# A change to a kernel

A Trainium2 kernel in raw Bass. Each change is traced through the code before it is run; then its result is given, and at the end why.

## The inputs

From the reference program:

~~~python
D_MODEL = 2048
BATCH = 1
SEQ = 256
DEPTH = 1
N_Q_HEADS = 16
N_KV_HEADS = 4
HEAD_DIM = 64
WINDOW = 128
ATTN_BLOCK = 128
N_BUCKETS = 32
MAX_DISTANCE = 128
GLA_HEADS = 4
GLA_DK = D_MODEL // 2 // GLA_HEADS
GLA_DV = D_MODEL // GLA_HEADS
GLA_LOWRANK = 16
GLA_NORMALIZER = 16.0
GLA_CHUNK = 64
D_FF = 5632
CONV_WIDTH = 3
EPS = 1e-6
NEG_INF = -1e30
ATTN_Q_W = N_Q_HEADS * HEAD_DIM
ATTN_KV_W = N_KV_HEADS * HEAD_DIM
GLA_K_W = GLA_HEADS * GLA_DK
GLA_V_W = GLA_HEADS * GLA_DV
IN_SPLITS = (ATTN_Q_W, ATTN_KV_W, ATTN_KV_W, GLA_K_W, GLA_K_W, GLA_V_W, GLA_V_W, GLA_LOWRANK, D_MODEL, D_MODEL)
D_IN = sum(IN_SPLITS)
kernel_name = "hybrid_swa_sink_gla_convffn_adaln"
_drawn_inputs = setup_inputs
def setup_inputs(seed: int = 0) -> dict:
    key = jax.random.key(seed)
    ks = jax.random.split(key, 24)
    f32 = jnp.float32
    L, D = DEPTH, D_MODEL
    def nrm(k, shape, scale):
        return jax.random.normal(k, shape, f32) * scale
    return {
        "x": nrm(ks[0], (BATCH, SEQ, D), 1.0),
        "c": nrm(ks[1], (BATCH, D), 1.0),
        "rel_bias_table": nrm(ks[2], (N_BUCKETS, N_Q_HEADS), 0.5),
        "w_ada": nrm(ks[3], (L, D, 6 * D), D ** -0.5),
        "b_ada": nrm(ks[4], (L, 6 * D), 0.02),
        "norm1_gain": 1.0 + nrm(ks[5], (L, D), 0.02),
        "w_in": nrm(ks[6], (L, D, D_IN), D ** -0.5),
        "q_norm_gain": 1.0 + nrm(ks[7], (L, HEAD_DIM), 0.02),
        "k_norm_gain": 1.0 + nrm(ks[8], (L, HEAD_DIM), 0.02),
        "attn_sinks": nrm(ks[9], (L, N_Q_HEADS), 0.5),
        "w_gk_up": nrm(ks[10], (L, GLA_LOWRANK, GLA_K_W), GLA_LOWRANK ** -0.5),
        "b_gk": nrm(ks[11], (L, GLA_K_W), 0.02),
        "gla_norm_gain": 1.0 + nrm(ks[12], (L, GLA_DV), 0.02),
        "w_branch_attn": nrm(ks[13], (L, ATTN_Q_W, D), ATTN_Q_W ** -0.5),
        "w_branch_gla": nrm(ks[14], (L, GLA_V_W, D), GLA_V_W ** -0.5),
        "w_out": nrm(ks[15], (L, D, D), D ** -0.5),
        "norm2_gain": 1.0 + nrm(ks[16], (L, D), 0.02),
        "w_ffn_up": nrm(ks[17], (L, D, 2 * D_FF), D ** -0.5),
        "ffn_conv_w": nrm(ks[18], (L, CONV_WIDTH, 2 * D_FF), CONV_WIDTH ** -0.5),
        "ffn_conv_b": nrm(ks[19], (L, 2 * D_FF), 0.02),
        "w_ffn_down": nrm(ks[20], (L, D_FF, D), D_FF ** -0.5),
    }
def setup_inputs(seed=0):
    import zlib
    import numpy as np
    out = dict(_drawn_inputs(seed))
    spreads = {}
    factors = {'norm1_gain': 5.208,
     'q_norm_gain': 8.0,
     'k_norm_gain': 8.0,
     'attn_sinks': 200.0,
     'b_gk': 8.0,
     'gla_norm_gain': 8.0,
     'norm2_gain': 14.109,
     'ffn_conv_b': 16.573,
     'rel_bias_table': 5.2}
    for name, (base, spread) in spreads.items():
        noise = np.random.default_rng([zlib.crc32(name.encode()), seed]).standard_normal(out[name].shape)
        drawn = base * np.exp(spread * noise) if base else spread * noise
        out[name] = __import__('jax').numpy.asarray(drawn.astype(out[name].dtype))
    for name, factor in factors.items():
        out[name] = (out[name] * factor).astype(out[name].dtype)
    return out
~~~

## The kernel

This version passes the check below. Parts that the changes do not touch are left out, as marked.

~~~python
from contextlib import ExitStack
import numpy as np
import concourse.bass as bass
from concourse import mybir
F32 = mybir.dt.float32
F32R = mybir.dt.float32r
ALU = mybir.AluOpType
ACT = mybir.ActivationFunctionType
AX = mybir.AxisListType
ds = bass.ds
P = 128
D = 2048
T = 256
KT = D // P
NB = 512
NT = NB // P
HQ, HKV, DH = 16, 4, 64
NBUCKETS, MAXDIST = 32, 128
GH, DK, DV, LR, CH = 4, 256, 512, 16, 64
FF = 5632
FT = FF // P
# ... lines 22 to 25 left out
C_AQ, C_AKV, C_GQ, C_GV, C_GR, C_GLR = 0, 1024, 1536, 3584, 5632, 7680
C_GA, C_GB = 7696, 9744
SLOTS = 4
AHEAD = 4
# ... lines 30 to 37 stand in the diff
U_MERGE = 120
MERGE_UNITS = 8 + 8 + 4 + 8
U_WOUT = U_MERGE + 4 * MERGE_UNITS
U_UP = U_WOUT + 32
UP_STEPS = FF // NB
# ... lines 43 to 50 stand in the diff
    return (np.arange(NBUCKETS)[:, None] == bucket[None, :]).astype(np.float32)
class Run:
    def __init__(self, base, i=None, per=0):
        self.base, self.i, self.per = base, i, per
    def at(self, k=0):
        return self.base + k if self.i is None else self.i * self.per + (self.base + k)
    def slot(self, k):
        return (self.base + k) % SLOTS
    def landed(self, k):
        n = 16 * ((self.base + k) // SLOTS + 1)
        return n if self.i is None else self.i * (16 * self.per // SLOTS) + n
    def shifted(self, k):
        return Run(self.base + k, self.i, self.per)
class Own:
    def __init__(self, eng, sem):
        self.eng, self.sem, self.n, self.i, self.per = eng, sem, 0, None, 0
# ... lines 67 to 75 left out
    def leave(self, turns):
        assert self.n - self.start == self.per, (self.n - self.start, self.per)
        self.n, self.i = self.start + turns * self.per, None
# ... lines 79 to 84 stand in the diff
    wo_u = wo[0].rearrange("(u k p) n -> u p k n", k=2, p=P)
    up_u = w_up[0].rearrange("(u k p) n -> u p k n", k=2, p=P)
    dn_u = w_dn[0].rearrange("(u k p) n -> u p k n", k=2, p=P)
# ... lines 88 to 91 left out
    def sb(name, at, shape, dt=F32):
        return nc.alloc_sbuf_tensor_at(name, shape, dt, offset=base + int(at * KB))
    h_hi = sb("h_hi", 0, [P, KT, T], F32R)
    h_lo = sb("h_lo", 16, [P, KT, T], F32R)
# ... lines 96 to 98 left out
    xT = sb("xT", 32, [P, KT, T])
    gv = sb("gv", 32, [P, GH, 2, DV])
    yg_lo = sb("yg_lo", 32, [P, KT, T], F32R)
# ... lines 102 to 107 stand in the diff
    gqk = sb("gqk", 80, [P, 2 * 8, T])
    m_hi = sb("m_hi", 80, [P, KT, T], F32R)
    vrows = sb("vrows", 96, [P, 5, P])
    lg = sb("lg", 96, [P, 8, T])
# ... lines 112 to 119 stand in the diff
    sq = sb("sq", 118, [P, NT, T])
    rstd = sb("rstd", 122, [P, NT, T])
    p1 = sb("p1", 118, [P, NT, 2 * P])
    p0 = sb("p0", 122, [P, NT, P])
    pt = sb("pt", 124, [P, 3, NB])
# ... lines 125 to 151 left out
    stage = sb("stage", 136, [P, SLOTS, 2, NB])
    w_hi = sb("w_hi", 152, [P, SLOTS, 2, NB], F32R)
    w_lo = sb("w_lo", 168, [P, SLOTS, 2, NB], F32R)
    ada = sb("ada", 184, [P, ADA_SLOTS, ADA_W])
    acc = sb("acc", 200, [P, ADA_W])
    acc_odd = sb("acc_odd", 99, [P, ADA_W])
# ... lines 158 to 163 left out
    vec = sb("vec", 205, [P, 5, P])
    def small(name, row, col, shape):
        return sb(name, 205 + (row * P + col) * 4 / KB, shape)
    a1, a2 = small("a1", 2, 88, [P, KT]), small("a2", 2, 104, [P, KT])
# ... lines 168 to 171 left out
    mod = small("mod", 4, 120, [P, 96])
# ... lines 173 to 175 left out
    at = sb("at", 115, [P, 384])
    ps = nc.alloc_psum_tensor("ps", [P, 2, NT, T], F32)
    b4 = nc.alloc_psum_tensor("b4", [P, NB], F32)
    b56 = nc.alloc_psum_tensor("b56", [P, NT, T], F32)
    b7 = nc.alloc_psum_tensor("b7", [P, NB], F32)
    ps_tok = ps[:].rearrange("p b j t -> p b (j t)").rearrange("p b (a n) -> p b a n", a=2)
    modp = b4[:, 0:ADA_COLS]
    hi_b4 = b4[:, T:2 * T]
    V_BADA = vec[:, 0, 0:96]
    V_G1 = vec[:, 0, 96:112]
# ... lines 186 to 191 left out
    with ExitStack() as ctx:
        def sem(name):
            return ctx.enter_context(nc.semaphore(name))
        stage_full = [sem(f"stage_full{i}") for i in range(SLOTS)]
        ada_full = [sem(f"ada_full{i}") for i in range(ADA_SLOTS)]
        hi_done = sem("hi_done")
        lo_done = sem("lo_done")
        used = sem("used")
        ps_free = [sem("ps_free0"), sem("ps_free1")]
        ada_done = sem("ada_done")
        mod_red = sem("mod_red")
        mod_ready = sem("mod_ready")
        acc_clear = sem("acc_clear")
        vec_in, x_in, misc_in = sem("vec_in"), sem("x_in"), sem("misc_in")
        consts, keep_ready = sem("consts"), sem("keep_ready")
        vec_tr, vec_ready = sem("vec_tr"), sem("vec_ready")
# ... lines 208 to 214 stand in the diff
        qk_sq, qk_sum, qk_rstd, k_ready, k_swapped = (
            sem("qk_sq"), sem("qk_sum"), sem("qk_rstd"), sem("k_ready"), sem("k_swapped"))
        scored, m_ready, exped, p_ready = sem("scored"), sem("m_ready"), sem("exped"), sem("p_ready")
# ... lines 218 to 237 left out
        def _(sp):
            def load(u, k, src):
                if u.base + k >= SLOTS:
                    sp.wait_ge(lo_done, u.at(k - SLOTS + 1))
                sp.dma_start(stage[:, u.slot(k)], src).then_inc(stage_full[u.slot(k)], 16)
            def load_ada(a, k, kt, col):
                if a.base + k >= ADA_SLOTS:
                    sp.wait_ge(ada_done, a.at(k - ADA_SLOTS + 1))
                src = ada_k[:, kt, col] if isinstance(kt, int) else ada_k[:, ds(kt, 1), col].rearrange("p k n -> p (k n)")
                sp.dma_start(ada[:, a.slot(k)], src).then_inc(ada_full[a.slot(k)], 16)
            def store(b):
                sp.wait_ge(outs_ready, b + 1)
                sp.dma_start(out_t[:, :, b * NB:(b + 1) * NB], outs[:, b % 2]).then_inc(stored, 16)
            def rows(dram, n):
                return dram.rearrange("(r f) -> r f", f=n)
            sp.dma_start(vrows[0:96, 0, :], rows(b_ada[0], P)).then_inc(vec_in, 16)
            sp.dma_start(vrows[96:112, 0, :], rows(g1[0], P)).then_inc(vec_in, 16)
            sp.dma_start(vrows[112:128, 0, :], rows(c[0], P)).then_inc(vec_in, 16)
            sp.dma_start(x_tok[:], x[0].rearrange("(t p) n -> p t n", p=P)).then_inc(x_in, 16)
            sp.dma_start(vrows[0:88, 1, :], rows(conv_b[0], P)).then_inc(vec_in, 16)
            sp.dma_start(vrows[88:104, 1, :], rows(g2[0], P)).then_inc(vec_in, 16)
            sp.dma_start(vrows[104:112, 1, :], rows(bgk[0], P)).then_inc(vec_in, 16)
            sp.dma_start(vrows[112:116, 1, :], rows(ggla[0], P)).then_inc(vec_in, 16)
            for half in range(2):
                cols = slice(half * DH, (half + 1) * DH)
                sp.dma_start(vrows[116:117, 1, cols], qg).then_inc(vec_in, 16)
                sp.dma_start(vrows[117:118, 1, cols], kg).then_inc(vec_in, 16)
            for tap in range(3):
                sp.dma_start(vrows[0:88, 2 + tap, :], rows(conv_w[0, tap], P)).then_inc(vec_in, 16)
            sp.dma_start(relt[:], rel).then_inc(misc_in, 16)
            sp.dma_start(hot[:], onehot).then_inc(misc_in, 16)
            sp.dma_start(snkrow[:], sinks).then_inc(misc_in, 16)
# ... lines 270 to 289 stand in the diff
                        u = Run(unit0 + 8 * b, i, 16)
                        a = Run(KT * chunk + 4 * b, i, 8)
                        for k in range(8):
                            load(u, k, views[k][:, :, ds(i * (2 * NB) + (col0 + b * NB), NB)])
                            if k >= 4:
                                load_ada(a, k - 4, i * 8 + (4 * b + k - 4), slice(chunk * ADA_W, (chunk + 1) * ADA_W))
            two_by_two(U_GQK, w_in_u, C_GQ, 4)
            two_by_two(U_GV, w_in_u, C_GV, 5)
            two_by_two(U_GR, w_in_u, C_GR, 6)
            with sp.Fori(1, 5) as i:
# ... lines 300 to 302 left out
                first = 0
# ... lines 304 to 312 left out
            sp.wait_ge(used, U_WOUT - 12)
            sp.dma_start(x1[:], xs).then_inc(x_back, 16)
# ... lines 315 to 326 left out
            sp.wait_ge(stored, 16 * 4)
        @block.gpsimd
        def _(pool):
# ... lines 330 to 332 left out
                                   pattern=[[-1, P]], channel_multiplier=1))
            own(pool.memset(ones[:], 1.0))
            own(pool.memset(halves[:], 0.0))
            own(pool.memset(halves[0:DH, 0:DH], 1.0))
# ... lines 337 to 343 stand in the diff
            pool.affine_select(out=bias[:, :, 0:P], in_=bias[:, :, 0:P], compare_op=ALU.is_gt, fill=MASKED,
                               base=0, pattern=[[0, HQ], [1, P]], channel_multiplier=-1).then_inc(bias_ready, 1)
            pool.wait_ge(bias_ready, 2)
# ... lines 347 to 370 left out
        def _(act):
            own = Own(act, act_own)
            def hi(u, k):
                act.wait_ge(stage_full[u.slot(k)], u.landed(k))
                if u.base + k >= SLOTS:
                    act.wait_ge(used, u.at(k - SLOTS + 1))
                act.activation(w_hi[:, u.slot(k)], stage[:, u.slot(k)], ACT.Copy).then_inc(hi_done, 1)
# ... lines 378 to 380 left out
            def results_out(b):
# ... lines 382 to 384 left out
                act.activation(outs[:, b % 2], b56[:].rearrange("p (a j) t -> p a (j t)", a=2), ACT.Copy).then_inc(outs_ready, 1)
            act.wait_ge(vec_ready, 1)
            act.activation(cact[:], V_C, ACT.Silu).then_inc(cact_ready, 1)
            for b in range(2):
                act.wait_ge(x_tr, 4 * (b + 1))
# ... lines 390 to 396 stand in the diff
            for k in range(4):
                hi(u, k)
            act.wait_ge(consts, 1)
            act.wait_ge(n1_sum, 1)
# ... lines 401 to 421 stand in the diff
                act.wait_ge(qk_sum, b + 1)
                rstd_of(rstd[:, 0:tiles], b56[:, 0:tiles], DH).then_inc(qk_rstd, 1)
            with act.Fori(0, 2) as i:
                for b in range(2):
                    u = Run(U_GQK + 8 * b, i, 16)
                    for k in range(AHEAD, 8 + AHEAD):
                        hi(u, k)
# ... lines 429 to 435 left out
            def probs_out(g):
                act.wait_ge(p_tr, g + 1)
                own(act.activation(pt[:, 0], b7[:], ACT.Copy))
                act.activation(pt[:, 1:3], b56[:], ACT.Copy).then_inc(pt_ready, 1)
            def attended_hi(g):
                act.wait_ge(pv_done, g + 1)
                act.activation(ya_hi[:, 2 * g:2 * g + 2].rearrange("p t (n q) -> p t n q", n=2),
                               b7[:].rearrange("p (n t q) -> p t n q", n=2, t=2), ACT.Copy).then_inc(yahi_done, 1)
            for g in range(4):
                u = Run(U_GV + 8 * g)
                hi(u, 4)
                if g == 0:
                    for m in range(8):
                        act.wait_ge(z_ps, m // 2 * 2 + 2)
                        zp = b56[:, m] if m < 4 else b7[:, (m - 4) * T:(m - 3) * T] if m < 6 else b56[:, m - 6]
                        act.activation(lg[:, m], zp, ACT.Identity, bias=V_BGK[:, m:m + 1]).then_inc(z_sb, 1)
# ... lines 452 to 457 left out
                act.activation(lnp[:], lnp[:], ACT.Ln, bias=1.0).then_inc(lnp_ready, 1)
# ... lines 459 to 480 left out
            for n in range(GH):
# ... lines 482 to 489 left out
                act.activation(at[CH:P, T + CH:T + P], b7[CH:P, T + CH:T + P], ACT.Copy).then_inc(at_sb, 1)
# ... lines 491 to 498 left out
                act.activation(osq[:], b56[:], ACT.Square).then_inc(osq_done, 1)
# ... lines 500 to 504 left out
                act.wait_ge(used, u.at(8))
                act.activation(sil[:], ps[:, (1 + n) % 2], ACT.Silu).then_inc(ps_free[(1 + n) % 2], 1)
                act.wait_ge(yt_ready, n + 1)
                act.activation(yg_hi[:, 4 * n:4 * n + 4], yt[:], ACT.Copy).then_inc(yghi_done, 1)
            with act.Fori(0, 4) as i:
                first = 0
                for b, (units, sig) in enumerate(((8, sig_a), (8, sig_b), (4, None), (8, None))):
# ... lines 512 to 514 left out
                    if sig is not None:
                        act.wait_ge(used, u.at(units))
                        act.activation(sig[:], ps[:, (1 + b) % 2], ACT.Sigmoid).then_inc(ps_free[(1 + b) % 2], 1)
                    first += units
                act.wait_ge(mrg_ready, i + 1)
                act.activation(m_hi[:, ds(i * 4, 4)], mrg[:], ACT.Copy).then_inc(mhi_done, 1)
            with act.Fori(0, 2) as i:
                for b in range(2):
# ... lines 523 to 525 left out
                    for half in range(2):
                        act.wait_ge(x1_done, i * 4 + (2 * b + half + 1))
                        act.activation(xsq2[:, 2 * half:2 * half + 2], x1[:, ds(i * 8 + (4 * b + 2 * half), 2)], ACT.Square).then_inc(x1sq_done, 1)
            act.wait_ge(n2_sum, 1)
            rstd_of(rs2[:], b7[:, 0:T], D).then_inc(n2_rstd, 1)
            for pair in range(8):
                act.wait_ge(h2f, pair + 1)
# ... lines 533 to 538 left out
            with act.Fori(0, UP_STEPS) as i:
                for b, cv in enumerate((cva, cvb)):
                    u = Run(U_UP + 8 * b, i, 16)
                    act.wait_ge(used, u.at(8))
                    for k in range(8):
                        if k < 2:
                            for j in (2 * k, 2 * k + 1):
                                col = i * NT + (b * FT + j)
                                act.activation(cv[:, j], ps[:, (1 + b) % 2, j], ACT.Identity,
                                               scale=vec[:, 4, ds(col, 1)], bias=vec[:, 1, ds(col, 1)]).then_inc(cv0, 1)
# ... lines 549 to 552 left out
                        if k == 4 and b == 1:
                            act.wait_ge(gf_done, i + 1)
                            act.activation(g_hi[:, ds(i * NT, NT)], cvb[:], ACT.Copy).then_inc(ghi_done, 1)
            for b in range(4):
                u = Run(U_DOWN + b * DOWN_UNITS)
                for k in range(8 + AHEAD if b == 0 else AHEAD, DOWN_UNITS + AHEAD):
                    if u.base + k < UNITS:
                        hi(u, k)
# ... lines 561 to 564 left out
        def _(dve):
            own = Own(dve, dve_own)
            TT, TS, STT = dve.tensor_tensor, dve.tensor_scalar, dve.scalar_tensor_tensor
            def lo(u, k):
                dve.wait_ge(hi_done, u.at(k + 1))
                TT(w_lo[:, u.slot(k)], stage[:, u.slot(k)], w_hi[:, u.slot(k)].bitcast(F32), ALU.subtract).then_inc(lo_done, 1)
            def times_c(a, k, kt, to=acc):
                dve.wait_ge(ada_full[a.slot(k)], a.landed(k))
                if a.base + k:
                    dve.wait_ge(ada_done, a.at(k))
                cc = cact[:, kt:kt + 1] if isinstance(kt, int) else cact[:, ds(kt, 1)]
                STT(out=to[:], in0=ada[:, a.slot(k)], scalar=cc, in1=to[:], op0=ALU.mult, op1=ALU.add).then_inc(ada_done, 1)
            def clear_acc():
# ... lines 578 to 584 stand in the diff
                for j in range(2):
                    kt = 2 * pair + j
                    f = STT(out=x_lo[:, kt], in0=xn(kt), scalar=shift(kt), in1=x_hi[:, kt].bitcast(F32), op0=ALU.add, op1=ALU.subtract)
                f.then_inc(ready, 1)
            dve.wait_ge(vec_tr, 5)
            own(dve.tensor_copy(vec[:, 0], b56[:, 0, 0:P]))
            dve.tensor_copy(vec[:, 1, 0:118], b56[:, 0, P:P + 118]).then_inc(vec_ready, 1)
            own(dve.tensor_copy(vec[:, 2, 0:88], b56[:, 1, 0:88]))
            own(dve.tensor_copy(vec[:, 3, 0:88], b56[:, 1, P:P + 88]))
            dve.tensor_copy(vec[:, 4, 0:88], b56[:, 2, 0:88]).then_inc(vec_ready, 1)
            clear_acc()
            own(dve.memset(acc_odd[:], 0.0))
            dve.wait_ge(x_tr, 16)
            dve.tensor_copy(xT[:, 8:10], b4[:].rearrange("p (a t) -> p a t", a=2)).then_inc(xT_dve, 1)
            dve.tensor_copy(xT[:, 10:14], b56[:]).then_inc(xT_dve, 1)
            dve.tensor_copy(xT[:, 14:16], b7[:].rearrange("p (a t) -> p a t", a=2)).then_inc(xT_dve, 1)
# ... lines 601 to 638 stand in the diff
                    STT(out=kT[:], in0=ps[:, 0, 0:2], scalar=V_KG, in1=rstd[:, 0:2], op0=ALU.mult, op1=ALU.mult).then_inc(k_ready, 1)
                    dve.tensor_copy(vt[:], ps[:, 0, 2:4]).then_inc(ps_free[0], 1)
                else:
                    dst = qT[:, 4 * (b - 1):4 * b]
# ... lines 643 to 648 stand in the diff
                    a = Run(KT * 4 + 4 * b, i, 8)
                    for k in range(AHEAD, 8 + AHEAD):
                        lo(u, k)
                        if k < 8:
                            times_c(a, k - 4, i * 8 + (4 * b + k - 4))
                    dve.wait_ge(used, u.at(8))
                    TS(gqk[:, ds(i * 8 + 4 * b, 4)], ps[:, (1 + b) % 2], 1.0, None, ALU.mult).then_inc(ps_free[(1 + b) % 2], 1)
# ... lines 656 to 658 left out
            def exponents(h):
# ... lines 660 to 665 left out
                TT(q3[:, :, 1:2], q3[:, :, 2:3], last[:, :, 1:2].broadcast_to([P, 2, 1, CH]), ALU.add).then_inc(gla_arg, 1)
            def decayed(h):
# ... lines 668 to 673 left out
                own(STT(out=qx[:, :, 0:2 * CH], in0=qv[:, :, 2 * CH:T], scalar=DK ** -0.5, in1=qx[:, :, 0:2 * CH], op0=ALU.mult, op1=ALU.mult))
                STT(out=qx[:, :, 2 * CH:3 * CH], in0=qv[:, :, 3 * CH:T], scalar=DK ** -0.5, in1=qx[:, :, 2 * CH:3 * CH], op0=ALU.mult, op1=ALU.mult).then_inc(gla_ready, 1)
            def attended_lo(g):
                dve.wait_ge(yahi_done, g + 1)
                TT(ya_lo[:, 2 * g:2 * g + 2].rearrange("p t (n q) -> p t n q", n=2),
                   b7[:].rearrange("p (n t q) -> p t n q", n=2, t=2),
                   ya_hi[:, 2 * g:2 * g + 2].rearrange("p t (n q) -> p t n q", n=2).bitcast(F32), ALU.subtract).then_inc(ya_ready, 1)
            for g in range(4):
                u = Run(U_GV + 8 * g)
                a = Run(KT * 5 + 4 * g)
                par = (1 + g) % 2
                lo(u, 4)
                times_c(a, 0, 4 * g)
                lo(u, 5)
                times_c(a, 1, 4 * g + 1)
                dve.wait_ge(lnp_ready, g + 1)
                dve.wait_ge(keep_ready, 1)
                own(STT(out=lg[:, 2 * g:2 * g + 2], in0=lg[:, 2 * g:2 * g + 2], scalar=0.0, in1=lnp[:], op0=ALU.min, op1=ALU.subtract))
                own(dve.tensor_tensor_scan(lg[:, 2 * g], keep[:], lg[:, 2 * g], 0.0, ALU.mult, ALU.add))
                dve.tensor_tensor_scan(lg[:, 2 * g + 1], keep[:], lg[:, 2 * g + 1], 0.0, ALU.mult, ALU.add).then_inc(lg_ready, 1)
                lo(u, 6)
                times_c(a, 2, 4 * g + 2)
                lo(u, 7)
# ... lines 697 to 699 left out
                dve.wait_ge(bias_ready, 2)
# ... lines 701 to 713 left out
                TT(esk[:], sink, mx[:], ALU.subtract).then_inc(m_ready, 1)
                lo(u, 8)
                times_c(a, 3, 4 * g + 3)
                lo(u, 9)
                lo(u, 10)
                dve.wait_ge(exped, g + 1)
                own(TT(rsum[:], rsum[:], esk[:], ALU.add))
                own(dve.reciprocal(rsum[:], rsum[:]))
                own(TT(p0[:], p0[:], rsum[:, 0].unsqueeze(2).broadcast_to([P, NT, P]), ALU.mult))
# ... lines 723 to 728 stand in the diff
            decayed(0)
            attended_lo(3)
            take_mod(5)
            for n in range(GH):
                par = (1 + n) % 2
                u = Run(U_GR + 8 * n)
                a = Run(KT * 6 + 4 * n)
                lo(u, 4)
                times_c(a, 0, 4 * n)
                lo(u, 5)
                times_c(a, 1, 4 * n + 1)
                if n < GH - 1:
                    dve.wait_ge(at_ps, n + 1)
                    exponents(n + 1)
                lo(u, 6)
                times_c(a, 2, 4 * n + 2)
                lo(u, 7)
                if n < GH - 1:
                    decayed(n + 1)
                lo(u, 8)
                times_c(a, 3, 4 * n + 3)
                lo(u, 9)
                lo(u, 10)
                dve.wait_ge(rsg_ready, n + 1)
                for j in range(NT):
                    f = STT(out=yt[:, j], in0=b56[:, j], scalar=V_GG[:, j:j + 1], in1=rsg[:], op0=ALU.mult, op1=ALU.mult)
                    own.note(f) if j < NT - 1 else own(f)
                lo(u, 11)
                dve.wait_ge(ps_free[par], 6 + n // 2 + n % 2)
                TT(yt[:], yt[:], sil[:], ALU.mult).then_inc(yt_ready, 1)
                dve.wait_ge(yghi_done, n + 1)
                TT(yg_lo[:, 4 * n:4 * n + 4], yt[:], yg_hi[:, 4 * n:4 * n + 4].bitcast(F32), ALU.subtract).then_inc(yg_ready, 1)
            take_mod(6)
            with dve.Fori(0, 4) as i:
                own.enter(i, 1)
                a = Run(KT * 7, i, KT)
                kt = 0
                first = 0
                for b, (units, extra) in enumerate(((8, (1, 1, 1, 2)), (8, (1, 1, 1, 2)), (4, ()), (8, (1, 2, 1, 2)))):
                    u = Run(U_MERGE + first, i, MERGE_UNITS)
                    par = (1 + b) % 2
                    for k in range(AHEAD, units + AHEAD):
                        lo(u, k)
                        for _ in range(extra[k - 4] if k < 8 and extra else 0):
                            times_c(a, kt, kt)
                            kt += 1
                    if b >= 2:
                        dve.wait_ge(used, u.at(units))
                        dve.wait_ge(ps_free[par], i * 2 + (6 + b))
                        if b == 2:
                            TT(mrg[:], ps[:, par], sig_a[:], ALU.mult).then_inc(ps_free[par], 1)
                        else:
                            TT(mrg2[:], ps[:, par], sig_b[:], ALU.mult).then_inc(ps_free[par], 1)
                            dve.wait_ge(ps_free[1], i * 2 + 9)
                            dve.wait_ge(ps_free[0], i * 2 + 10)
                            TT(mrg[:], mrg[:], mrg2[:], ALU.add).then_inc(mrg_ready, 1)
                            dve.wait_ge(mhi_done, i + 1)
                            TT(m_lo[:, ds(i * 4, 4)], mrg[:], m_hi[:, ds(i * 4, 4)].bitcast(F32), ALU.subtract).then_inc(m_done, 1)
                    first += units
                dve.wait_ge(mod_red, i + 8)
                TT(mod[:, ds(i * 8 + 56, 8)], modp, vec[:, 0, ds(i * 8 + 56, 8)], ALU.add).then_inc(mod_ready, 1)
# ... lines 790 to 793 left out
            dve.wait_ge(mod_ready, 11)
            with dve.Fori(0, 2) as i:
                own.enter(i, 2 * 1)
                for b in range(2):
# ... lines 798 to 804 left out
                    dve.wait_ge(used, u.at(8))
# ... lines 806 to 813 left out
                    TT(sqsum[:], sqsum[:], xsq2[:, 2:4], ALU.add).then_inc(ps_free[par], 1)
# ... lines 815 to 817 left out
            dve.wait_ge(mod_ready, 12)
# ... lines 819 to 822 left out
            for pair in range(8):
                if pair >= 2:
                    dve.wait_ge(h2_ready, pair - 1)
# ... lines 826 to 833 left out
            with dve.Fori(0, UP_STEPS) as i:
                own.enter(i, 2 * 7)
                for b, cv in enumerate((cva, cvb)):
                    par = (1 + b) % 2
                    u = Run(U_UP + 8 * b, i, 16)
                    for k in range(8):
                        lo(u, 8 + AHEAD + k)
                        if k < 2:
                            tiles = (2 * k, 2 * k + 1)
# ... lines 843 to 851 left out
                        if k == 3 and b == 1:
                            dve.wait_ge(ps_free[0], i + 19)
                            dve.wait_ge(sil_done, i + 1)
                            TT(cvb[:], cva[:], cvb[:], ALU.mult).then_inc(gf_done, 1)
                        if k == 5 and b == 1:
                            dve.wait_ge(ghi_done, i + 1)
                            TT(g_lo[:, ds(i * NT, NT)], cvb[:], g_hi[:, ds(i * NT, NT)].bitcast(F32), ALU.subtract).then_inc(g_ready, 1)
                own.leave(UP_STEPS)
            for b in range(4):
# ... lines 861 to 865 left out
                dve.wait_ge(used, u.at(DOWN_UNITS))
# ... lines 867 to 870 left out
                for j in range(NT):
                    kt = 4 * b + j
                    STT(out=ytmp[:, par, j], in0=ps[:, par, j], scalar=mod[:, 5 * KT + kt:5 * KT + kt + 1], in1=x1[:, kt], op0=ALU.mult, op1=ALU.add).then_inc(y_tile, 1)
        @block.tensor
        def _(pe):
            def mm(out, lhsT, rhs, start, stop=False):
                return pe.matmul(out, lhsT, rhs, start=start, stop=stop, skip_group_check=True)
            def unit(u, k, par, xh, xl, last, kind="feature"):
                pe.wait_ge(lo_done, u.at(k + 1))
                s = u.slot(k)
                for q in range(2):
                    kt = 2 * k + q
                    end = last and q == 1
                    if kind in ("feature", "keys+values"):
                        for j in range(NT if kind == "feature" else 2):
                            cols = slice(j * P, (j + 1) * P)
                            o = ps[:, par, j]
                            mm(o, w_hi[:, s, q, cols], xh[:, kt], kt == 0 and j % 2 == 0)
                            mm(o, w_hi[:, s, q, cols], xl[:, kt], False)
                            f = mm(o, w_lo[:, s, q, cols], xh[:, kt], False, end)
                    if kind == "keys+values":
                        for t in range(2):
                            o = ps[:, par, 2 + t]
                            tok = slice(t * P, (t + 1) * P)
                            mm(o, xh[:, kt, tok], w_hi[:, s, q, T:2 * T], kt == 0 and t == 0)
                            mm(o, xl[:, kt, tok], w_hi[:, s, q, T:2 * T], False)
                            f = mm(o, xh[:, kt, tok], w_lo[:, s, q, T:2 * T], False, end)
                    if kind == "token":
                        for t in range(2):
                            o = ps_tok[:, par, t]
                            tok = slice(t * P, (t + 1) * P)
                            mm(o, xh[:, kt, tok], w_hi[:, s, q], kt == 0)
                            mm(o, xl[:, kt, tok], w_hi[:, s, q], False)
                            f = mm(o, xh[:, kt, tok], w_lo[:, s, q], False, end)
                f.then_inc(used, 1)
            def free(par, n):
                pe.wait_ge(ps_free[par], n)
            def reduce_mod(chunk):
                pe.wait_ge(ada_done, (chunk + 1) * KT)
                if chunk:
                    pe.wait_ge(mod_ready, chunk)
                sums = acc_odd if chunk in (1, 3) else acc
                for j in range(ADA_COLS):
                    f = mm(b4[:, j:j + 1], sums[:, j * P:(j + 1) * P], ones[:, 0:1], True, True)
                f.then_inc(mod_red, 1)
# ... lines 916 to 921 left out
            for kt in range(KT):
# ... lines 923 to 930 left out
                if kt == 8:
                    pe.wait_ge(vec_ready, 2)
# ... lines 933 to 936 left out
            pe.wait_ge(xT_dve, 3)
            mm(b4[:, 16:32], ones[0:1, :], snkrow[:], True, True).then_inc(snk_ps, 1)
            for kt in range(KT):
                if kt % 4 == 0:
# ... lines 941 to 974 stand in the diff
                tok = slice(t * P, (t + 1) * P)
                o = b4[:, T + t * LR:T + (t + 1) * LR]
                for kt in range(KT):
                    mm(o, h_hi[:, kt, tok], wgl_hi[:, kt], kt == 0)
                    mm(o, h_lo[:, kt, tok], wgl_hi[:, kt], False)
                    f = mm(o, h_hi[:, kt, tok], wgl_lo[:, kt], False, kt == KT - 1)
            f.then_inc(glr_ps, 1)
            head_sums(2)
# ... lines 983 to 991 left out
            def scores(g):
                for t in range(NT):
                    half = t % 2
# ... lines 995 to 1019 left out
            pe.wait_ge(k_swapped, 32)
            for g in range(4):
# ... lines 1022 to 1024 left out
                for k in range(8):
                    unit(u, k, par, h_hi, h_lo, k == 7, "token")
                    if g == 0 and k == 0:
# ... lines 1028 to 1030 left out
                        for m in range(8):
# ... lines 1032 to 1034 left out
                            mm(zp, wgk_s[:, m * P:(m + 1) * P], glrT[:], True, True).then_inc(z_ps, 1)
# ... lines 1036 to 1039 left out
                    if k == 3:
                        if g:
                            pe.wait_ge(ya_ready, g)
                        else:
                            pe.wait_ge(z_sb, 8)
                            pe.wait_ge(mod_ready, 5)
# ... lines 1046 to 1050 left out
            with pe.Fori(0, 2) as i:
                for b in range(2):
# ... lines 1053 to 1079 left out
                    pe.wait_ge(mod_ready, 6)
# ... lines 1081 to 1088 left out
            with pe.Fori(0, 4) as i:
                first = 0
# ... lines 1091 to 1097 left out
                pe.wait_ge(ada_done, i * KT + 8 * KT)
                pe.wait_ge(mod_ready, i + 7)
# ... lines 1100 to 1159 left out
~~~

## The check

Each version is built for the chip and then run in the instruction-level simulator with its race detector on. The run must end, and the outputs must be finite and agree with the reference within bounds. A version can fail by a data race, a semaphore race, a deadlock, NaN or inf, wrong values, a read of memory that it has not written, or a refusal by the build. The simulator fills memory that was never written with NaN and refuses most reads of bytes that still belong to an earlier tile.

## Change 1, to the kernel above

~~~diff
--- before.py
+++ after.py
@@ -30,8 +30,7 @@
 ADA_SLOTS = 4
 ADA_W = 1024
 ADA_COLS = ADA_W // P
-U_AKV = 0
-U_AQ = 8
+U_AQ1 = 16
 U_GQK = 24
 U_GV = 56
 U_GR = 88
@@ -43,8 +42,10 @@
 U_DOWN = U_UP + 16 * UP_STEPS
 DOWN_UNITS = FT // 2
 UNITS = U_DOWN + 4 * DOWN_UNITS
+QK_STEPS = ((12, 16, 12), (16, 20, 16), (20, 28, 24))
+MOD_TILE = (0, 16, 8, 24, 32, 40, 48, 56, 64, 72, 80, 88)
 def one_hot_distances():
-    dist = (np.arange(2 * P - 1) - (P - 1)) % P
+    dist = (P - 1 - np.arange(3 * P - 1)) % P
     half = NBUCKETS // 2
     large = half + (np.log(np.maximum(dist, 1) / half) / np.log(MAXDIST / half) * (NBUCKETS - half)).astype(np.int64)
     bucket = np.where(dist < half, dist, np.minimum(large, NBUCKETS - 1))
@@ -79,6 +80,7 @@
 def layer(nc, x, c, rel, w_ada, b_ada, g1, w_in, qg, kg, sinks, wgk, bgk, ggla, wba, wbg, wo, g2,
           w_up, conv_w, conv_b, w_dn, onehot, out):
     xs = nc.dram_tensor("x_featuremajor", (P, KT, T), F32, kind="Internal").ap()
+    rel_dram = nc.dram_tensor("bias_by_distance", (HQ, 3 * P - 1), F32, kind="Internal").ap()
     w_in_u = w_in[0].rearrange("(u k p) n -> u p k n", k=2, p=P)
     wba_u = wba[0].rearrange("(u k p) n -> u p k n", k=2, p=P)
     wbg_u = wbg[0].rearrange("(u k p) n -> u p k n", k=2, p=P)
@@ -102,6 +104,7 @@
     bias = sb("bias", 48, [P, HQ, 2 * P])
     yg_hi = sb("yg_hi", 48, [P, KT, T], F32R)
     x_sq = sb("x_sq", 64, [P, KT, T])
+    xn = sb("xn", 64, [P, KT, T])
     ya_hi = sb("ya_hi", 64, [P, 8, T], F32R)
     ya_lo = sb("ya_lo", 72, [P, 8, T], F32R)
     x_tok = sb("x_tok", 80, [P, 2, D])
@@ -112,8 +115,9 @@
     sig_a = sb("sig_a", 96, [P, NT, T])
     sig_b = sb("sig_b", 100, [P, NT, T])
     qT = sb("qT", 104, [P, 8, T])
-    hot = sb("hot", 104, [NBUCKETS, 2 * P - 1])
-    relt = sb("relt", 105, [NBUCKETS, HQ])
+    hot = sb("hot", 104, [NBUCKETS, 3 * P - 1])
+    relt = sb("relt", 106, [NBUCKETS, HQ])
+    rel_rows = sb("rel_rows", 80, [HQ, 3 * P - 1])
     kT = sb("kT", 112, [P, 2, T])
     kS = sb("kS", 114, [P, 2, T])
     vt = sb("vt", 116, [P, 2, 2 * P])
@@ -208,7 +212,8 @@
         x_tr, xT_act, xT_dve, xs_out = sem("x_tr"), sem("xT_act"), sem("xT_dve"), sem("xs_out")
         xsq_done, n1_sum, n1_rstd = sem("xsq_done"), sem("n1_sum"), sem("n1_rstd")
         cact_ready = sem("cact_ready")
-        bias_ps, bias_sb, bias_ready = sem("bias_ps"), sem("bias_sb"), sem("bias_ready")
+        rel_ps, rel_sb, rel_out, bias_in, bias_ready = (
+            sem("rel_ps"), sem("rel_sb"), sem("rel_out"), sem("bias_in"), sem("bias_ready"))
         snk_ps, snk_ready = sem("snk_ps"), sem("snk_ready")
         wgl_hi_done, wgl_ready = sem("wgl_hi_done"), sem("wgl_ready")
         hf_done, hhi_done, h_ready = sem("hf_done"), sem("hhi_done"), sem("h_ready")
@@ -270,20 +275,37 @@
             sp.dma_start(wgl[:], w_in[0, :, C_GLR:C_GLR + LR].rearrange("(k p) n -> p k n", p=P)).then_inc(misc_in, 16)
             sp.dma_start(wgk_s[:], wgk[0]).then_inc(misc_in, 16)
             u = Run(0)
+            def load_half(half, b, k):
+                col = (C_AKV, C_AQ)[b]
+                load(u, 8 * half + 4 * b + k, w_in_u[4 * half + k][:, :, col:col + NB])
             for k in range(4):
-                load(u, k, w_in_u[k][:, :, C_AKV:C_AKV + NB])
+                load_half(0, 0, k)
             a = Run(0)
-            for n in range(64):
-                load_ada(a, n, n % KT, slice((n // KT) * ADA_W, (n // KT + 1) * ADA_W))
+            for n in range(4 * KT):
+                col = MOD_TILE[n // KT] * P
+                load_ada(a, n, n % KT, slice(col, col + ADA_W))
+                if n in (30, 32, 34, 36):
+                    load_half(0, 1, (n - 30) // 2)
+                if n in (50, 52, 54, 56):
+                    load_half(1, 0, (n - 50) // 2)
+                if n == 28:
+                    sp.wait_ge(rel_sb, 1)
+                    sp.dma_start(rel_dram, rel_rows[:]).then_inc(rel_out, 16)
+            sp.wait_ge(xT_act, 2)
+            sp.wait_ge(xT_dve, 3)
+            sp.dma_start(xs, xT[:]).then_inc(xs_out, 16)
+            for k in range(4):
+                load_half(1, 1, k)
+            for k in range(4):
+                load(Run(U_AQ1), k, w_in_u[k][:, :, C_AQ + NB:C_AQ + 2 * NB])
+            sp.wait_ge(k_ready, 1)
+            sp.dma_start(kS[0:DH], kT[DH:P]).then_inc(k_swapped, 16)
+            sp.dma_start(kS[DH:P], kT[0:DH]).then_inc(k_swapped, 16)
             for k in range(4, 8):
-                load(u, k, w_in_u[k][:, :, C_AKV:C_AKV + NB])
-            for b in range(2):
-                for k in range(8):
-                    load(Run(U_AQ + 8 * b), k, w_in_u[k][:, :, C_AQ + b * NB:C_AQ + (b + 1) * NB])
-                if b == 0:
-                    sp.wait_ge(k_ready, 1)
-                    sp.dma_start(kS[0:DH], kT[DH:P]).then_inc(k_swapped, 16)
-                    sp.dma_start(kS[DH:P], kT[0:DH]).then_inc(k_swapped, 16)
+                load(Run(U_AQ1), k, w_in_u[k][:, :, C_AQ + NB:C_AQ + 2 * NB])
+            sp.wait_ge(rel_out, 16)
+            by_query = bass.AP(rel_dram.tensor, P - 1, [[-1, P], [3 * P - 1, HQ], [1, 2 * P]])
+            sp.dma_start(bias[:], by_query).then_inc(bias_in, 16)
             def two_by_two(unit0, views, col0, chunk):
                 with sp.Fori(0, 2) as i:
                     for b in range(2):
@@ -337,7 +359,7 @@
             own(pool.memset(halves[DH:P, DH:P], 1.0))
             pool.memset(eps[:], EPS).then_inc(consts, 1)
             pool.wait_ge(consts, 1)
-            pool.wait_ge(bias_sb, 2)
+            pool.wait_ge(bias_in, 16)
             pool.affine_select(out=bias[:, :, P:2 * P], in_=bias[:, :, P:2 * P], compare_op=ALU.is_ge, fill=MASKED,
                                base=0, pattern=[[0, HQ], [-1, P]], channel_multiplier=1).then_inc(bias_ready, 1)
             pool.wait_ge(bias_ready, 1)
@@ -390,7 +412,6 @@
                 act.activation(xT[:, 4 * b:4 * b + 4], ps[:, b], ACT.Copy).then_inc(xT_act, 1)
             act.wait_ge(xT_act, 2)
             act.wait_ge(xT_dve, 3)
-            act.dma_start(xs, xT[:]).then_inc(xs_out, 16)
             for b in range(4):
                 act.activation(x_sq[:, 4 * b:4 * b + 4], xT[:, 4 * b:4 * b + 4], ACT.Square).then_inc(xsq_done, 1)
             u = Run(0)
@@ -401,21 +422,24 @@
             rstd_of(rstd[:, 0], b7[:, 0:T], D).then_inc(n1_rstd, 1)
             act.wait_ge(misc_in, 16 * 5)
             act.activation(wgl_hi[:], wgl[:], ACT.Copy).then_inc(wgl_hi_done, 1)
-            act.wait_ge(bias_ps, 1)
-            by_head = ps[:].rearrange("p b j t -> p (b j t)").rearrange("p (j h) -> p h j", h=HQ)
-            act.activation(bias[:, :, P:2 * P], by_head, ACT.Copy).then_inc(bias_sb, 1)
-            act.activation(bias[:, :, 0:P], by_head, ACT.Copy).then_inc(bias_sb, 1)
-            for pair in range(8):
+            act.wait_ge(rel_ps, 1)
+            act.activation(rel_rows[:], b56[0:HQ].rearrange("p j t -> p (j t)")[:, 0:3 * P - 1], ACT.Copy).then_inc(rel_sb, 1)
+            def h_hi_of(pair):
                 act.wait_ge(hf_done, pair + 1)
                 for kt in (2 * pair, 2 * pair + 1):
-                    f = act.activation(h_hi[:, kt], xT[:, kt], ACT.Identity, bias=mod[:, kt:kt + 1])
+                    f = act.activation(h_hi[:, kt], xn[:, kt], ACT.Identity, bias=mod[:, kt:kt + 1])
                 f.then_inc(hhi_done, 1)
-            for b in range(3):
-                u = Run(8 * b)
-                for k in range(AHEAD, 8 + AHEAD):
+            for pair in range(4):
+                h_hi_of(pair)
+            for k in range(4, 12):
+                hi(u, k)
+            for pair in range(4, 8):
+                h_hi_of(pair)
+            for b, (first, end, done) in enumerate(QK_STEPS):
+                for k in range(first, end):
                     hi(u, k)
                 tiles = 2 if b == 0 else 4
-                act.wait_ge(used, 8 * b + 8)
+                act.wait_ge(used, done)
                 if b:
                     act.wait_ge(ps_free[(b - 1) % 2], 1)
                 act.activation(sq[:, 0:tiles], ps[:, b % 2, 0:tiles], ACT.Square).then_inc(qk_sq, 1)
@@ -578,7 +602,8 @@
                 own(dve.memset(acc[:], 0.0))
             def take_mod(chunk, clear=acc):
                 dve.wait_ge(mod_red, chunk + 1)
-                TT(mod[:, 8 * chunk:8 * chunk + 8], modp, V_BADA[:, 8 * chunk:8 * chunk + 8], ALU.add).then_inc(mod_ready, 1)
+                m = slice(MOD_TILE[chunk], MOD_TILE[chunk] + ADA_COLS)
+                TT(mod[:, m], modp, V_BADA[:, m], ALU.add).then_inc(mod_ready, 1)
                 own(dve.memset(clear[:], 0.0))
             def lo_of(xn, shift, x_hi, x_lo, pair, hi_there, ready):
                 dve.wait_ge(hi_there, pair + 1)
@@ -601,38 +626,45 @@
             dve.wait_ge(cact_ready, 1)
             a = Run(0)
             u = Run(0)
-            for n in range(64):
+            def h_parts(first, end):
+                tiles = slice(2 * first, 2 * end)
+                own(STT(out=a1[:, tiles], in0=mod[:, KT + 2 * first:KT + 2 * end], scalar=1.0, in1=vec[:, 0, 96 + 2 * first:96 + 2 * end],
+                        op0=ALU.add, op1=ALU.mult))
+                for pair in range(first, end + 1):
+                    if pair < end:
+                        for kt in (2 * pair, 2 * pair + 1):
+                            f = STT(out=xn[:, kt], in0=xT[:, kt], scalar=a1[:, kt:kt + 1], in1=rstd[:, 0], op0=ALU.mult, op1=ALU.mult)
+                        f.then_inc(hf_done, 1)
+                    if pair > first:
+                        lo_of(lambda kt: xn[:, kt], lambda kt: mod[:, kt:kt + 1], h_hi, h_lo, pair - 1, hhi_done, h_ready)
+            for n in range(4 * KT):
                 times_c(a, n, n % KT, (acc, acc_odd)[n // KT % 2])
-                if n >= KT and n % KT == 6:
-                    chunk = n // KT - 1
-                    take_mod(chunk, (acc, acc_odd)[chunk % 2])
                 if n == 10:
                     dve.wait_ge(snk_ps, 1)
                     dve.tensor_copy(snk[:], b4[:, 16:32]).then_inc(snk_ready, 1)
-                if n in (34, 35, 36, 37):
-                    lo(u, n - 34)
-                if n == 40:
+                if n == 19:
+                    take_mod(0)
+                if n in (22, 23, 24, 25):
+                    lo(u, n - 22)
+                if n == 28:
                     dve.wait_ge(wgl_hi_done, 1)
                     TT(wgl_lo[:], wgl[:], wgl_hi[:].bitcast(F32), ALU.subtract).then_inc(wgl_ready, 1)
-            dve.wait_ge(mod_red, 4)
-            TT(mod[:, 24:32], modp, V_BADA[:, 24:32], ALU.add).then_inc(mod_ready, 1)
+                if n == 35:
+                    take_mod(1, acc_odd)
+                    dve.wait_ge(n1_rstd, 1)
+                    dve.wait_ge(xsq_done, 4)
+                    h_parts(0, 4)
+                if n in (44, 46, 48, 50):
+                    lo(u, (n - 44) // 2 + 4)
+                if n in (56, 58, 60, 62):
+                    lo(u, (n - 56) // 2 + 8)
+                if n == 61:
+                    take_mod(2)
+            take_mod(3, acc_odd)
             dve.wait_ge(mod_ready, 4)
-            own(STT(out=a1[:], in0=mod[:, KT:2 * KT], scalar=1.0, in1=V_G1, op0=ALU.add, op1=ALU.mult))
-            dve.wait_ge(n1_rstd, 1)
-            dve.wait_ge(xs_out, 16)
-            dve.wait_ge(xsq_done, 4)
-            def h_lo_of(pair):
-                lo_of(lambda kt: xT[:, kt], lambda kt: mod[:, kt:kt + 1], h_hi, h_lo, pair, hhi_done, h_ready)
-            for pair in range(8):
-                for kt in (2 * pair, 2 * pair + 1):
-                    f = STT(out=xT[:, kt], in0=xT[:, kt], scalar=a1[:, kt:kt + 1], in1=rstd[:, 0], op0=ALU.mult, op1=ALU.mult)
-                f.then_inc(hf_done, 1)
-                if pair:
-                    h_lo_of(pair - 1)
-            h_lo_of(7)
-            for b in range(3):
-                u = Run(8 * b)
-                for k in range(AHEAD, 8 + AHEAD):
+            h_parts(4, 8)
+            for b, (first, end, done) in enumerate(QK_STEPS):
+                for k in range(first, end):
                     lo(u, k)
                 dve.wait_ge(qk_rstd, b + 1)
                 if b == 0:
@@ -643,6 +675,7 @@
                     STT(out=dst, in0=ps[:, b % 2], scalar=V_QG, in1=rstd[:], op0=ALU.mult, op1=ALU.mult).then_inc(ps_free[b % 2], 1)
             dve.wait_ge(glr_ps, 1)
             dve.tensor_copy(glr[:], b4[:, T:T + 2 * LR].rearrange("p (a n) -> p a n", a=2)).then_inc(glr_sb, 1)
+            dve.wait_ge(rel_out, 16)
             with dve.Fori(0, 2) as i:
                 for b in range(2):
                     u = Run(U_GQK + 8 * b, i, 16)
@@ -723,6 +756,7 @@
                 TT(p1[:], p1[:], rsum[:, 1].unsqueeze(2).broadcast_to([P, NT, 2 * P]), ALU.mult).then_inc(p_ready, 1)
                 lo(u, 11)
                 dve.wait_ge(used, u.at(8))
+                dve.wait_ge(xs_out, 16)
                 dve.tensor_copy(gv[:, g], ps_tok[:, par]).then_inc(ps_free[par], 1)
             dve.wait_ge(lg_ready, 4)
             exponents(0)
@@ -941,34 +975,35 @@
                     pe.wait_ge(xsq_done, kt // 4 + 1)
                 f = mm(b7[:, 0:T], ones[:], x_sq[:, kt], kt == 0, kt == KT - 1)
             f.then_inc(n1_sum, 1)
-            pe.wait_ge(xT_act, 2)
-            flat = ps[:].rearrange("p b j t -> p (b j t)")
-            for chunk in range(4):
-                for j in range(P):
-                    if j // 48 == chunk:
-                        f = mm(flat[:, j * HQ:(j + 1) * HQ], hot[:, P - 1 - j:2 * P - 1 - j], relt[:], True, True)
-                if chunk == 0:
-                    pe.wait_ge(snk_ready, 1)
-                if chunk == 2:
-                    f.then_inc(bias_ps, 1)
-                reduce_mod(chunk)
+            pe.wait_ge(vec_ready, 2)
+            mm(b56[0:HQ].rearrange("p j t -> p (j t)")[:, 0:3 * P - 1], relt[:], hot[:], True, True).then_inc(rel_ps, 1)
+            pe.wait_ge(snk_ready, 1)
+            reduce_mod(0)
+            reduce_mod(1)
             def head_sums(b):
                 pe.wait_ge(qk_sq, b + 1)
                 f = mm(b56[:, 0:2], halves[:], sq[:, 0:2], True, True)
                 if b:
                     f = mm(b56[:, 2:4], halves[:], sq[:, 2:4], True, True)
                 f.then_inc(qk_sum, 1)
-            pe.wait_ge(bias_sb, 2)
-            for b in range(3):
-                u = Run(8 * b)
-                if b == 2:
-                    free(0, 1)
-                for k in range(8):
-                    if b == 0:
-                        pe.wait_ge(h_ready, k + 1)
-                    unit(u, k, b % 2, h_hi, h_lo, k == 7, "keys+values" if b == 0 else "feature")
-                    if b and k == 0:
-                        head_sums(b - 1)
+            pe.wait_ge(xT_act, 2)
+            for half in range(2):
+                for b in range(2):
+                    for k in range(4 * half, 4 * half + 4):
+                        if b == 0:
+                            pe.wait_ge(h_ready, k + 1)
+                        unit(Run(4 * half + 4 * b), k, b, h_hi, h_lo, k == 7, "feature" if b else "keys+values")
+                        if b and k == 4:
+                            pe.wait_ge(rel_sb, 1)
+                            head_sums(0)
+                if half == 0:
+                    reduce_mod(2)
+                    reduce_mod(3)
+            free(0, 1)
+            for k in range(8):
+                unit(Run(U_AQ1), k, 0, h_hi, h_lo, k == 7)
+                if k == 0:
+                    head_sums(1)
             pe.wait_ge(wgl_ready, 1)
             pe.wait_ge(mod_ready, 4)
             for t in range(2):
~~~

### Trace

**Step 1. Hunks in order.**
- Constants: `U_AKV`/`U_AQ` go, `U_AQ1 = 16` comes. `QK_STEPS` and `MOD_TILE` are new, and the one-hot table grows to 383 columns, reversed.
- A DRAM tensor `rel_dram` [16, 383] is added.
- SBUF: `xn` at 64 KB, `hot` widened at 104, `relt` at 106, `rel_rows` at 80.
- Semaphores: `bias_ps`/`bias_sb` give way to `rel_ps`, `rel_sb`, `rel_out`, `bias_in`.
- SP: key/value and first query weights load in halves. Ada chunks go in tile order 0, 16, 8, 24. The xs store moves here, and the bias goes through DRAM.
- Pool: waits `bias_in`.
- ACT: writes `rel_rows`, splits `h_hi`, and follows `QK_STEPS`.
- DVE: `take_mod` uses `MOD_TILE`; `h_parts` is new; there are new waits on `rel_out` and `xs_out`.
- PE: one bias matmul into `b56`, interleaved halves, and `reduce_mod` split.

**Step 2. Bias values.** The table holds `dist = (127 - m) % 128`. `by_query` starts at 127 with steps -1, 383, 1, so `bias[p,h,n]` reads index 127-p+n, distance (p-n) % 128. The index runs from 0 (p=127, n=0) to 382 (p=0, n=255), inside a row of 383. The old code read column 127-j+q, distance (q-j) % 128, for both halves. For n ≥ 128, (p-n) % 128 equals (p-(n-128)) % 128, so the values agree. Two affine selects then mask as before.

**Step 3. Legality of the bias path.** The matmul has K=32, M=16, N=383; its output is 1532 bytes from the start of `b56`, within one 2 KiB bank. ACT reads PSUM and writes SBUF. The DRAM source pattern puts the -1 step on a DRAM dimension; the SBUF side is the plain whole tensor. The Trainium skill's warnings about partition steps concern SBUF sides, and it does not say that a negative DRAM step is refused. The inner run is 1024 bytes and there are 2048 runs, far below 65,535 per engine. The builder's view of the negative step remains a small doubt.

**Step 4. Is `b56` free for the bias matmul and afterwards?** DVE read it for `vec` and for `xT[:, 10:14]`. PE has `xT_dve, 3` earlier and `pe.wait_ge(vec_ready, 2)` now. The next PE writer, `head_sums(0)`, follows `pe.wait_ge(rel_sb, 1)`, so ACT's read cannot collide.

**Step 5. SBUF overlays.**
- `rel_rows` lies on `x_tok`. ACT writes after `rel_ps`, which PE raises after all its transposes. Then `gqk` at 80 is written after `dve.wait_ge(rel_out, 16)`.
- `hot` ends at 105.5 KB, `relt` takes 64 bytes at 106. Placement of `snkrow` and its neighbours is in lines left out.
- `xn` lies on `x_sq`. DVE first waits `n1_rstd, 1`, which follows PE's read of `x_sq`, and `xsq_done, 4`.
- `ya_hi` over `xn` comes far later, behind `h_ready`.
- `xT` is no longer overwritten by h. Its next writer is `gv`, after `dve.wait_ge(xs_out, 16)`. The later `x1` load waits `used, U_WOUT - 12`, which follows that copy through `ps_free`.

**Step 6. Can ACT overwrite `rstd[:, 0]` while `h_parts(4, 8)` needs it?** ACT's first `sq`/`rstd` step waits `used, 12`. The first twelve PE units are half 0 b0 (0..3), b1 (4..7), half 1 b0 (8..11). The last waits `h_ready, 8`, after every read of `rstd[:, 0]`. The threshold 12 closes it.

**Step 7. Unit numbering.** SP uses `8*half + 4*b + k`: 0..3, 4..7, 8..11, 12..15. PE uses `Run(4*half + 4*b)` at k: half 0 b1 k=0 gives 4; half 1 b0 k=4 gives 8; half 1 b1 k=7 gives 15. They match, and kt = 2k+q runs 0..15 for both outputs. Start flags fire only at kt 0; b0 and b1 sit in different banks, so interleaving clears no open group.

**Step 8. Modulation.** Chunks 0..3 load columns 0, 2048, 1024, 3072. `take_mod` writes tiles 0, 16, 8, 24 with matching `V_BADA`. `h_parts(0, 4)` needs shift 0..7 and scale 16..23: chunks 0 and 1, ready at n=35. `h_parts(4, 8)` needs 8..15 and 24..31, after `mod_ready, 4`. Later chunks keep 8*chunk. `acc` is cleared at n=19 before n=32; `acc_odd` at n=35 before n=48; `acc` again at n=61 before chunk 4.

Is `mod[:, 16:24]` read too early, since the first call has no `mod_ready` wait? The `own(dve.memset(...))` in `take_mod` sits between. Other uses, such as `own(TT(rsum...))` followed by a reciprocal, show that `own` waits for its instruction, although its body is left out. The Trainium skill's VectorE page says one intervening DVE op removes the stale read.

**Step 9. Deadlock, first stretch.** SP at n=28 waits `rel_sb`. ACT reaches it after hi 0..3, `n1_sum` and `wgl_hi`; PE's `rel_ps` precedes any `reduce_mod`. Nothing there needs later ada tiles. DVE at n=10 needs `snk_ps`, raised before. At n=19 `mod_red` 1 needs `ada_done` 16. At n=35 `mod_red` 2 needs `ada_done` 32 and `mod_ready` 1. All are met.

**Step 10. Middle.** SP loads unit 4 at n=30, needing `lo_done` 1 (DVE n=22), and unit 8 at n=50, needing `lo_done` 5 (n=44). It loads unit 11 at n=56, needing 8 (n=50). The four ada slots keep SP within four tiles of DVE, and each needed point lies behind. ACT hi 11 waits `used` 8, whose unit 7 needs lo 7 at n=50 and `h_ready` 4 from n=35. DVE's n=61 wait for `mod_red` 3 needs units 0..7 and `ada_done` 48. `reduce_mod(3)` needs n=63 and `mod_ready` 3; `take_mod(3)` then follows.

**Step 11. End.** Loads 12..15 need `lo_done` 9..12, reached at n=62. `head_sums(0)` follows unit 12 and needs `qk_sq` 1, which ACT raises after hi 15 (`used` 12). SP's `k_ready` wait needs lo 12..15 and `qk_rstd` 1 but no later unit, and units 16..19 are already queued. Step (16, 20, 16): hi 19 needs `used` 16. Step (20, 28, 24): hi 27 needs `used` 24 and units 24..27, which SP loads after the bias DMA. GQK resumes at 28, as `k` starts at `AHEAD`. No cycle appears.

**Step 12. Remaining waits.** PE no longer waits for `bias_sb`, since `ps` no longer carries bias; `xT_act, 2` still guards `ps`. `b4` keeps `snk_ready` and the `mod_ready` ladder. The wait that covers `hot` and `relt` (`misc_in` on PE) is in left-out lines ahead of the `snkrow` matmul.

**Step 13. Weighing.** No fault was found. The riskiest new access is the negative-step read of `rel_dram`, closed in order by `sp.wait_ge(rel_out, 16)` and in range by offset `P - 1`. Next comes the early `mod` read, closed by `own` in `take_mod`. Residual doubt lies in unseen placements near 106 KB and in the builder's handling of that pattern. The forecast is a pass.

Verdict before the run: it passes the check (chance of passing: 83 in 100).

### Result

The version was refused by the build.

~~~text
ValueError: I-336: neuron-cc cannot compile the DMA traced at kernel.py:308. Its source access pattern on bias_by_distance is [[-1, 128], [383, 16], [1, 256]] ([step, count] in elements, after Bass reshaped it to match the other side), starting at element 127. Dim 0 has a step of -1, and only a later dim may step backwards through DRAM. Issue one DMA for each step of dim 0, or copy in forward order and reorder afterwards (a matmul with a flipped identity reverses the partitions of finite values).
  line 1193, in kernel: r = run_bass_kernel_spmd(nc, [arrays], core_ids=[0])
~~~

## Trying a fix

The message refuses the source of `sp.dma_start(bias[:], by_query)`: [[-1, 128], [383, 16], [1, 256]] from element 127. Change 1 wrote it as `[[-1, P], [3 * P - 1, HQ], [1, 2 * P]]`, so its dim 0, which pairs with the query partitions of `bias`, walks DRAM backwards. Steps 3 and 13 named this as a doubt and bounded the range, which does not help. A repair needs the same values with a forward dim 0. The table repeats every 128 elements, so a step of 127 reaches the same distances as a step of -1. That needs a periodic row of 127 + 127*127 + 256 = 16512 = 129*128 elements per head. Storing `rel_rows[:, 0:P]` 129 times supplies it and keeps one load with contiguous runs. No other printed DMA steps backwards.

~~~diff
--- before.py
+++ after.py
@@ -81,5 +81,5 @@
           w_up, conv_w, conv_b, w_dn, onehot, out):
     xs = nc.dram_tensor("x_featuremajor", (P, KT, T), F32, kind="Internal").ap()
-    rel_dram = nc.dram_tensor("bias_by_distance", (HQ, 3 * P - 1), F32, kind="Internal").ap()
+    rel_dram = nc.dram_tensor("bias_by_distance", (HQ, (P + 1) * P), F32, kind="Internal").ap()
     w_in_u = w_in[0].rearrange("(u k p) n -> u p k n", k=2, p=P)
     wba_u = wba[0].rearrange("(u k p) n -> u p k n", k=2, p=P)
@@ -291,5 +291,6 @@
                 if n == 28:
                     sp.wait_ge(rel_sb, 1)
-                    sp.dma_start(rel_dram, rel_rows[:]).then_inc(rel_out, 16)
+                    sp.dma_start(rel_dram.rearrange("h (r q) -> h r q", q=P),
+                                 rel_rows[:, 0:P].unsqueeze(1).broadcast_to([HQ, P + 1, P])).then_inc(rel_out, 16)
             sp.wait_ge(xT_act, 2)
             sp.wait_ge(xT_dve, 3)
@@ -305,5 +306,5 @@
                 load(Run(U_AQ1), k, w_in_u[k][:, :, C_AQ + NB:C_AQ + 2 * NB])
             sp.wait_ge(rel_out, 16)
-            by_query = bass.AP(rel_dram.tensor, P - 1, [[-1, P], [3 * P - 1, HQ], [1, 2 * P]])
+            by_query = bass.AP(rel_dram.tensor, P - 1, [[P - 1, P], [(P + 1) * P, HQ], [1, 2 * P]])
             sp.dma_start(bias[:], by_query).then_inc(bias_in, 16)
             def two_by_two(unit0, views, col0, chunk):
~~~

Index 127 + 127p + n equals 127 - p + n modulo 128, so each value is the intended one. The last index within a head is 127 + 16129 + 255 = 16511, the end of its row of 16512. The semaphore counts stay as they were. The store now repeats its SBUF source with a step of 0 and writes 16 * 129 runs of 512 bytes, each destination element once. The risks are the builder's handling of that broadcast and a fault that the refusal hid; both look small. Chance of passing: 82 in 100.

The patched version passed the check.

The pass confirms that the build takes both the forward `by_query` and the broadcast store, and that the outputs agree with the reference; the patched version was not run on a chip. The patch cures the fault: no dim 0 steps backwards. It gives up the small table, 16512 elements a head in DRAM instead of 383. Columns 128 to 382 of `hot` still go through the matmul and fill the same columns of `rel_rows`, which nothing reads any more, so both could shrink to `P` columns.

## Why change 1 failed

The deciding rule comes from the build's message: in a DMA's access pattern, dim 0 may not step backwards through DRAM; only a later dim may. Range and order do not enter into it.

Before the change no DMA carried the bias. PE made it from forward slices of `hot`, one matmul for each key position `j` with the queries on the output partitions, and ACT copied it from PSUM into both halves of `bias`, so no DRAM pattern existed to be refused.

The trace in hindsight. Step 3 went wrong. It reached the right operand, noted that "The DRAM source pattern puts the -1 step on a DRAM dimension", and then took the pattern as near enough to legal. "A small doubt" was carried into a pass at 83. It also treated the three dims alike, although the negative step sits on dim 0, the one that meets the partitions of `bias[:]`.

Step 13 repeated this: it named the same access the riskiest, but closed it with `sp.wait_ge(rel_out, 16)` and the offset `P - 1`. Those settle order and range, and neither bears on whether the pattern can be compiled.

The arithmetic of Steps 2 and 3 holds. The failing version never reached the simulator; the patched version keeps the schedule of Steps 9 to 11, and its run ended without a deadlock.

To carry over. When a change introduces a DRAM access pattern for a DMA, check the sign of the step in dim 0 as a question of its own, apart from range and ordering: this build refuses a backward dim 0, and a periodic table, repeated far enough and read with a positive step of period minus one, gives the same values.
